# A change to a kernel

A Trainium2 kernel in Tile. Each change is traced through the code before it is run; then its result is given, and at the end why.

## The inputs

From the reference program:

~~~python
D_MODEL = 1024
BATCH = 1
SEQ = 1024
DEPTH = 1
N_MIXERS = 4
HEAD_DIM = 64
N_Q_HEADS = D_MODEL // HEAD_DIM
N_KV_HEADS = 4
GQA_GROUP = N_Q_HEADS // N_KV_HEADS
ATTN_Q_DIM = N_Q_HEADS * HEAD_DIM
ATTN_KV_DIM = N_KV_HEADS * HEAD_DIM
ATTN_IN_DIM = ATTN_Q_DIM + 2 * ATTN_KV_DIM
SWA_WINDOW = 128
SWA_BLOCK = 128
MOBA_BLOCK = 256
MOBA_TOP_K = 3
MOBA_Q_CHUNK = 64
GLA_HEADS = 4
GLA_KEY_DIM = D_MODEL // (2 * GLA_HEADS)
GLA_VAL_DIM = D_MODEL // GLA_HEADS
GLA_GATE_RANK = 16
GLA_GATE_TEMP = 16.0
GLA_IN_DIM = 2 * GLA_HEADS * GLA_KEY_DIM + 2 * GLA_HEADS * GLA_VAL_DIM + GLA_GATE_RANK
HGRN_EXPAND = 128
HGRN_HEADS = D_MODEL // HGRN_EXPAND
HGRN_KEY_DIM = HGRN_EXPAND
HGRN_VAL_DIM = D_MODEL // HGRN_HEADS
HGRN_IN_DIM = 4 * D_MODEL
LIN_CHUNK = 64
D_FF = ((8 * D_MODEL + 3 * 256 - 1) // (3 * 256)) * 256
RMS_EPS = 1e-6
kernel_name = 'hybrid_swa_moba_gla_hgrn2_trunk'
_drawn_inputs = setup_inputs
def setup_inputs(seed: int = 0) -> dict:
    key = jax.random.key(seed)
    ks = jax.random.split(key, 20)
    n_a, n_b, n_c, n_d = [(DEPTH - kind + N_MIXERS - 1) // N_MIXERS for kind in range(N_MIXERS)]
    def normal(k, shape):
        return jax.random.normal(k, shape, jnp.float32)
    def dense(k, shape, fan_in):
        return normal(k, shape) * (fan_in ** -0.5)
    def gain(k, shape):
        return 1.0 + 0.02 * normal(k, shape)
    return {
        'x': normal(ks[0], (BATCH, SEQ, D_MODEL)),
        'norm_mix': gain(ks[1], (DEPTH, D_MODEL)),
        'norm_ffn': gain(ks[2], (DEPTH, D_MODEL)),
        'swa_w_in': dense(ks[3], (n_a, D_MODEL, ATTN_IN_DIM), D_MODEL),
        'swa_sinks': 0.5 * normal(ks[4], (n_a, N_Q_HEADS)),
        'swa_w_out': dense(ks[5], (n_a, ATTN_Q_DIM, D_MODEL), ATTN_Q_DIM),
        'moba_w_in': dense(ks[6], (n_b, D_MODEL, ATTN_IN_DIM), D_MODEL),
        'moba_w_out': dense(ks[7], (n_b, ATTN_Q_DIM, D_MODEL), ATTN_Q_DIM),
        'gla_w_in': dense(ks[8], (n_c, D_MODEL, GLA_IN_DIM), D_MODEL),
        'gla_w_decay_up': dense(ks[9], (n_c, GLA_GATE_RANK, GLA_HEADS * GLA_KEY_DIM), GLA_GATE_RANK),
        'gla_b_decay': 0.1 * normal(ks[10], (n_c, GLA_HEADS * GLA_KEY_DIM)),
        'gla_out_norm': gain(ks[11], (n_c, GLA_VAL_DIM)),
        'gla_w_out': dense(ks[12], (n_c, GLA_HEADS * GLA_VAL_DIM, D_MODEL), GLA_HEADS * GLA_VAL_DIM),
        'hgrn_w_in': dense(ks[13], (n_d, D_MODEL, HGRN_IN_DIM), D_MODEL),
        'hgrn_lb_logits': 0.5 * normal(ks[14], (DEPTH, HGRN_HEADS * HGRN_KEY_DIM)),
        'hgrn_out_norm': gain(ks[15], (n_d, HGRN_VAL_DIM)),
        'hgrn_w_out': dense(ks[16], (n_d, HGRN_HEADS * HGRN_VAL_DIM, D_MODEL), HGRN_HEADS * HGRN_VAL_DIM),
        'ffn_w_gate_up': dense(ks[17], (DEPTH, D_MODEL, 2 * D_FF), D_MODEL),
        'ffn_w_down': dense(ks[18], (DEPTH, D_FF, D_MODEL), D_FF),
        'final_norm': gain(ks[19], (D_MODEL,)),
    }
def setup_inputs(seed=0):
    import zlib
    import numpy as np
    out = dict(_drawn_inputs(seed))
    spreads = {}
    factors = {'norm_mix': 5.393, 'norm_ffn': 3.905, 'final_norm': 22.731, 'swa_sinks': 33.859}
    for name, (base, spread) in spreads.items():
        noise = np.random.default_rng([zlib.crc32(name.encode()), seed]).standard_normal(out[name].shape)
        drawn = base * np.exp(spread * noise) if base else spread * noise
        out[name] = __import__('jax').numpy.asarray(drawn.astype(out[name].dtype))
    for name, factor in factors.items():
        out[name] = (out[name] * factor).astype(out[name].dtype)
    return out
~~~

## The kernel

This version passes the check below.

~~~python
from contextlib import ExitStack
import numpy as np
import concourse.bass as bass
import concourse.tile as tile
from concourse import mybir
from concourse._compat import with_exitstack
from concourse.masks import make_identity
F32 = mybir.dt.float32
F32R = mybir.dt.float32r
AF = mybir.ActivationFunctionType
ALU = mybir.AluOpType
PSUM = bass.MemoryType.PSUM
DRAM = bass.MemoryType.DRAM
P = 128
T = 1024
D = 1024
NT = T // P
NK = D // P
HD = 64
NH = 16
NKV = 4
G = NH // NKV
FF = 2816
NF = FF // P
EPS = 1e-6
NEG = -3.0e38
@with_exitstack
def trunk_kernel(
    ctx: ExitStack,
    tc: tile.TileContext,
    x: bass.AP,
    norm_mix: bass.AP,
    norm_ffn: bass.AP,
    w_in: bass.AP,
    sinks: bass.AP,
    w_out: bass.AP,
    w_gu: bass.AP,
    w_dn: bass.AP,
    norm_fin: bass.AP,
    out: bass.AP,
):
    nc = tc.nc
    x = x[0]
    w_in = w_in[0]
    w_out = w_out[0]
    w_gu = w_gu[0]
    w_dn = w_dn[0]
    out = out[0]
    def f(ap):
        return ap.bitcast(F32)
    def split(hi, lo, src, hi_eng, lo_eng):
        if hi_eng is nc.scalar:
            nc.scalar.activation(hi, src, AF.Copy)
        else:
            hi_eng.tensor_copy(hi, src)
        lo_eng.tensor_tensor(lo, src, f(hi), ALU.subtract)
    const = ctx.enter_context(tc.tile_pool(name="const", bufs=1))
    hpool = ctx.enter_context(tc.tile_pool(name="hpool", bufs=1))
    rows = ctx.enter_context(tc.tile_pool(name="rows", bufs=1, side="right", reuse_waits="tile"))
    wp = ctx.enter_context(tc.tile_pool(name="wp", bufs=3, side="right"))
    dram = ctx.enter_context(tc.tile_pool(name="scratch", bufs=1, space=DRAM))
    psg = ctx.enter_context(tc.tile_pool(name="psum_g", bufs=4, space=PSUM))
    psa = ctx.enter_context(tc.tile_pool(name="psum_a", bufs=4, space=PSUM))
    ident = const.tile([P, P], F32, name="ident")
    small = const.tile([P, 2 + 3 * NH + 8], F32, name="small")
    sink_bc, sink_sc, nslope = (small[:, 2 + i * NH : 2 + (i + 1) * NH] for i in range(3))
    qscale = small[:, 2 + 3 * NH :]
    HH = hpool.tile([P, 4, 2, NK, 2 * P], F32R, name="HH")
    q_dram = [[dram.tile([P, 4, G, P], F32, name=f"qs_{i}_{kv}") for kv in range(NKV)] for i in range(2)]
    x2_dram = [dram.tile([P, D], F32, name=f"x2s_{t}") for t in range(NT)]
    act_dram = [dram.tile([P, T], F32, name=f"act_{c}") for c in range(NF)]
    def hslot(t):
        return HH[:, t // 2], (t % 2) * P
    def o_slot(n, p):
        off = (n % 2) * P
        return HH[:, n // 2, :, p * G : (p + 1) * G, off : off + P]
    def row(name, tag):
        return rows.tile([P, D], F32, tag=tag, name=name, bufs={"xa": 4, "xb": 2, "wbc": 1}[tag])
    def stats(name):
        return rows.tile([P, 4], F32, tag="ssq", name=name, bufs=4)
    class Norm:
        def __init__(self, t, xt, w_row, key):
            self.t, self.xt, self.w_row, self.key = t, xt, w_row, key
        def scale(self, halves=False):
            key = f"{self.key}_{self.t}"
            self.xn = row(f"xn_{key}", "xb")
            ssq = stats(f"ssq_{key}")
            if halves:
                h = D // 2
                nc.scalar.activation(self.xn[:, :h], self.xt[:, :h], AF.Square, accum_out=ssq[:, 0:1])
                nc.vector.scalar_tensor_tensor(
                    self.xn[:, h:], self.xt[:, h:], 1.0, self.xt[:, h:], ALU.mult, ALU.mult, accum_out=ssq[:, 3:4]
                )
                nc.gpsimd.tensor_tensor(ssq[:, 0:1], ssq[:, 0:1], ssq[:, 3:4], ALU.add)
            else:
                nc.scalar.activation(self.xn, self.xt, AF.Square, accum_out=ssq[:, 0:1])
            nc.gpsimd.tensor_scalar(ssq[:, 1:2], ssq[:, 0:1], 1.0 / D, EPS, ALU.mult, ALU.add)
            nc.gpsimd.tensor_tensor(ssq[:, 2:3], ssq[:, 1:2], small[:, 0:1], ALU.pow)
            self.r = ssq[:, 2:3]
        def apply(self, parts=1):
            w = D // parts
            for i in range(parts):
                s = slice(i * w, i * w + w)
                nc.vector.scalar_tensor_tensor(
                    self.xn[:, s], self.xt[:, s], self.r, self.w_row[:, s], ALU.mult, ALU.mult
                )
        def transpose(self):
            self.pts = []
            for b in range(2):
                pt = psa.tile([P, 4, P], F32, tag="a", name=f"pt_{self.key}_{self.t}_{b}")
                for i in range(4):
                    k = 4 * b + i
                    nc.tensor.transpose(pt[:, i, :], self.xn[:, k * P : (k + 1) * P], ident)
                self.pts.append(pt)
        def store(self):
            slot, off = hslot(self.t)
            for b in range(2):
                hi = slot[:, 0, 4 * b : 4 * b + 4, off : off + P]
                lo = slot[:, 1, 4 * b : 4 * b + 4, off : off + P]
                split(hi, lo, self.pts[b], nc.scalar, nc.vector)
    class Weights:
        def __init__(self):
            self.jobs, self.nl, self.ns, self.lo = [], 0, 0, {}
            self.target, self.held = 0, False
        def add(self, key, shape, loader, lo_eng, alloc=None):
            alloc = alloc or (lambda shape, name: wp.tile(shape, F32R, tag="wc", name=name, bufs=3))
            self.jobs.append((key, shape, loader, lo_eng, alloc))
        def load(self, upto):
            while self.nl < min(upto, len(self.jobs)):
                key, shape, loader, _, _ = self.jobs[self.nl]
                raw = wp.tile([P] + shape, F32, tag="raw", name=f"raw_{key}", bufs=3)
                loader(raw)
                self.lo[self.nl] = raw
                self.nl += 1
        def split(self, upto):
            while self.ns < min(upto, len(self.jobs)):
                self.load(self.ns + 1)
                key, shape, _, lo_eng, alloc = self.jobs[self.ns]
                w = alloc([P, 2] + shape, f"wc_{key}")
                split(w[:, 0], w[:, 1], self.lo[self.ns], nc.scalar, lo_eng)
                self.lo[self.ns] = w
                self.ns += 1
                self.load(self.ns + 3)
        def want(self, upto):
            self.target = max(self.target, upto)
            if not self.held:
                self.split(self.target)
        def get(self, i):
            self.split(i + 1)
            return self.lo[i]
    W = Weights()
    def cols(src, c0, cn=P):
        def go(raw):
            nc.sync.dma_start(raw, src[:, c0 : c0 + cn].rearrange("(k p) n -> p k n", p=P))
        return go
    def wo_rows(c, nh, raw):
        p, g = c // G, c % G
        for par in range(2):
            r0 = ((2 * p + par) * G + g) * HD
            nc.sync.dma_start(
                raw[par * HD : (par + 1) * HD],
                w_out[r0 : r0 + 2 * HD, nh * 512 : nh * 512 + 512].rearrange("(c d) n -> d c n", d=HD),
            )
    for half in range(2):
        for i in range(10):
            c0 = D + i * P if i < 2 else (i - 2) * P
            W.add(f"c{half}_{i}", [NK, P], cols(w_in, c0), nc.gpsimd)
    def add_wo(key, c, nh, eng, alloc=None):
        jobs[key, c // 2] = len(W.jobs)
        W.add(f"{key}_{nh}_{c}", [2, 512], lambda raw: wo_rows(c, nh, raw), eng, alloc)
    jobs = {}
    for nh in range(2):
        for c in range(0, 8, 2):
            add_wo(f"o0{nh}", c, nh, nc.gpsimd)
    for key, engs in (("oA", (nc.gpsimd, nc.gpsimd)), ("oB", (nc.vector, nc.gpsimd))):
        for c in range(0, 8, 2):
            for nh in range(2):
                add_wo(f"{key}{nh}", c, nh, engs[nh])
    class Stream:
        def __init__(self, gen):
            self.gen, self.late, self.done = gen, [], False
        def tick(self):
            ready = [e for e in self.late if e[0] <= 0]
            self.late = [[e[0] - 1, e[1]] for e in self.late if e[0] > 0]
            for e in ready:
                e[1]()
        def run(self, n):
            for _ in range(n):
                try:
                    delayed = next(self.gen)
                except StopIteration:
                    self.done = True
                    break
                if delayed:
                    self.late.append([6, delayed])
                self.tick()
        def finish(self):
            while not self.done:
                self.run(1)
            for e in self.late:
                e[1]()
            self.late = []
    def gemm_steps(ps, wc, half, ahead, delayed):
        hh = HH[:, 2 * half : 2 * half + 2]
        n = 0
        for k in range(NK):
            for wl, hl in ((0, 0), (0, 1), (1, 0)):
                nc.tensor.matmul(
                    ps, wc[:, wl, k], hh[:, :, hl, k, :], start=(n == 0), stop=(n == 3 * NK - 1)
                )
                n += 1
                if n == 8:
                    ahead()
                yield delayed if n == 3 * NK else None
    vpool_cm = tc.tile_pool(name="vpool", bufs=1)
    vpool = vpool_cm.__enter__()
    VV = vpool.tile([P, NT, 2, 4, HD], F32R, name="VV")
    kpool_cm = tc.tile_pool(name="kpool", bufs=1, side="right")
    kpool = kpool_cm.__enter__()
    KH = kpool.tile([P, NKV, T], F32R, name="KH")
    KL = kpool.tile([P, NKV, T], F32R, name="KL")
    early_cm = tc.tile_pool(name="early", bufs=1)
    early = early_cm.__enter__()
    new_qst = [lambda name: early.tile([P, 2, 4, P], F32R, tag="qst", name=name, bufs=2)]
    def slope(h):
        return float(np.exp2(np.float32(-8.0 * (h + 1) / NH)))
    def qkv_steps(half):
        for i in range(10):
            ts_ = slice(half * 512, half * 512 + 512)
            j = half * 10 + i
            wc = W.get(j)
            ps = psg.tile([P, 512], F32, tag="g", name=f"pc_{half}_{i}")
            def evac(i=i, ps=ps, ts_=ts_):
                if i < 2:
                    for par in range(2):
                        r = slice(par * HD, par * HD + HD)
                        r2 = slice((1 - par) * HD, (1 - par) * HD + HD)
                        kv = 2 * i + par
                        nc.scalar.activation(KH[r, kv, ts_], ps[r], AF.Copy)
                        nc.vector.tensor_tensor(KL[r, kv, ts_], ps[r], f(KH[r, kv, ts_]), ALU.subtract)
                        nc.sync.dma_start(f(KH[r2, kv, ts_]), f(KH[r, kv, ts_]))
                        nc.sync.dma_start(f(KL[r2, kv, ts_]), f(KL[r, kv, ts_]))
                    return
                kv, gp = (i - 2) // 2, (i - 2) % 2
                qst = new_qst[0](f"qst_{half}_{i}")
                pv = ps.rearrange("p (n q) -> p n q", n=4)
                qsc = qscale[:, i - 2 : i - 1]
                nc.scalar.activation(qst[:, 0], pv, AF.Copy, scale=qsc)
                nc.vector.scalar_tensor_tensor(qst[:, 1], pv, qsc, f(qst[:, 0]), ALU.mult, ALU.subtract)
                for gi in range(2):
                    src = f(qst[gi * HD : (gi + 1) * HD])
                    for hl in range(2):
                        row = hl if kv % 2 == 0 else 1 - hl
                        dst = q_dram[half][kv][row * HD : (row + 1) * HD, :, gp * 2 + gi]
                        nc.sync.dma_start(dst, src[:, hl])
            yield from gemm_steps(ps, wc, half, lambda j=j: W.want(j + 3), evac)
    manual = tc.manual_schedule()
    manual.__enter__()
    xts = {}
    def load_x(t):
        xts[t] = row(f"x_{t}", "xa")
        nc.sync.dma_start(xts[t], x[t * P : (t + 1) * P, :])
    wbc = row("wbc_mix", "wbc")
    wv = early.tile([P, 2, NK, 256], F32R, name="wv")
    wv_raw = [wp.tile([P, 4, 256], F32, tag="raw", name=f"wv_raw_{i}", bufs=3) for i in range(2)]
    def load_wv(k2):
        nc.sync.dma_start(
            wv_raw[k2],
            w_in[k2 * 512 : k2 * 512 + 512, 1280:1536].rearrange("(k p) n -> p k n", p=P),
        )
    load_x(0)
    nc.scalar.dma_start(wbc, norm_mix[0].partition_broadcast(P))
    load_wv(0)
    load_x(1)
    load_wv(1)
    load_x(2)
    load_x(3)
    nc.sync.dma_start(sink_bc, sinks[0].partition_broadcast(P))
    W.load(3)
    make_identity(nc, ident)
    nc.gpsimd.memset(small[:, 0:1], -0.5)
    warm = psa.tile([P, 4, P], F32, tag="a", name="warm")
    for i in range(24):
        nc.tensor.transpose(warm[:, i % 4, :], ident, ident)
    norms = {}
    def wv_hi(k2):
        s = slice(4 * k2, 4 * k2 + 4)
        nc.scalar.activation(wv[:, 0, s], wv_raw[k2], AF.Copy)
    def wv_lo(k2, eng):
        s = slice(4 * k2, 4 * k2 + 4)
        eng.tensor_tensor(wv[:, 1, s], wv_raw[k2], f(wv[:, 0, s]), ALU.subtract)
    vps = {}
    def v_mm(t, part, order):
        slot, off = hslot(t)
        if part == 0:
            vps[t] = psg.tile([P, 4, HD], F32, tag="g", name=f"pv_{t}")
        seq = [(0, hl, 4 * kh + k) for kh in range(2) for hl in range(2) for k in range(4)]
        seq += [(1, 0, k) for k in range(NK)]
        for n, (wl, hl, k) in list(enumerate(seq))[order]:
            nc.tensor.matmul(
                vps[t], slot[:, hl, k, off : off + P], wv[:, wl, k], start=(n == 0), stop=(n == 3 * NK - 1)
            )
    def v_evac(t):
        vt = VV[:, t].rearrange("p a (b c) d -> p a b c d", b=2)
        pv = vps[t].rearrange("p (a b) d -> p a b d", a=2)
        for par in range(2):
            nc.scalar.activation(vt[:, :, par, par, :], pv[:, :, par, :], AF.Copy)
        for par in range(2):
            nc.vector.tensor_tensor(
                vt[:, :, par, 1 - par, :], pv[:, :, par, :], f(vt[:, :, par, par, :]), ALU.subtract
            )
    def n_scale(t, **k):
        norms[t] = Norm(t, xts[t], wbc, "a")
        norms[t].scale(**k)
    n_scale(0, halves=True)
    nc.vector.tensor_copy(wv[:, 0, :4], wv_raw[0])
    norms[0].apply(parts=2)
    load_x(4)
    norms[0].transpose()
    wv_lo(0, nc.gpsimd)
    n_scale(1)
    norms[0].store()
    wv_hi(1)
    norms[1].apply()
    load_x(5)
    wv_lo(1, nc.vector)
    n_scale(2)
    for t in range(1, 4):
        cut = 16 if t == 1 else 12
        v_mm(t - 1, 0, slice(0, cut))
        norms[t].transpose()
        norms[t].store()
        n_scale(t + 2)
        norms[t + 1].apply()
        if t + 5 < NT:
            load_x(t + 5)
        v_mm(t - 1, 1, slice(cut, 24))
        v_evac(t - 1)
        if t > 1:
            W.split(t - 1)
    v_mm(3, 0, slice(0, 24))
    v_evac(3)
    for b in range(8):
        for gi in range(2):
            nc.gpsimd.memset(qscale[gi * HD : (gi + 1) * HD, b : b + 1], HD**-0.5 / slope(2 * b + gi))
    for h in range(NH):
        nc.gpsimd.memset(nslope[:, h : h + 1], -slope(h))
    s0 = Stream(qkv_steps(0))
    for t in range(4, NT):
        s0.run(12)
        norms[t].transpose()
        norms[t].store()
        if t + 2 < NT:
            n_scale(t + 2)
        if t + 1 < NT:
            norms[t + 1].apply()
        s0.run(12)
        v_mm(t, 0, slice(0, 24))
        s0.run(4)
        v_evac(t)
    early_cm.__exit__(None, None, None)
    att_cm = tc.tile_pool(name="att", bufs=2)
    att = att_cm.__enter__()
    new_qst[0] = lambda name: row(name, "xa").bitcast(F32R).rearrange("p (a n q) -> p a n q", a=2, n=4)
    dist = att.tile([P, 2 * P], F32, name="dist", bufs=1)
    junk = att.tile([P, 512], mybir.dt.bfloat16, name="junk", bufs=1)
    def make_tables():
        nc.gpsimd.iota(
            dist, [[-1, 2 * P]], base=P, channel_multiplier=1, allow_small_or_imprecise_dtypes=True
        )
        nc.gpsimd.affine_select(dist, dist, [[-1, 2 * P]], ALU.is_ge, -NEG, base=P, channel_multiplier=1)
        nc.gpsimd.affine_select(dist, dist, [[1, 2 * P]], ALU.is_gt, -NEG, base=0, channel_multiplier=-1)
        for h in range(NH):
            nc.gpsimd.tensor_scalar(
                sink_sc[:, h : h + 1], sink_bc[:, h : h + 1], 1.0 / slope(h), 0.0, ALU.mult, ALU.add
            )
    class Unit:
        def __init__(self, u):
            self.n, self.kv = u // NKV, u % NKV
            self.key = f"{self.n}_{self.kv}"
            self.p, self.par = self.kv // 2, self.kv % 2
            self.rows = slice(self.par * HD, self.par * HD + HD)
            self.orow = slice((1 - self.par) * HD, (1 - self.par) * HD + HD)
            self.b0 = 0 if self.n else P
        def load(self):
            self.qt = att.tile([P, G, P], F32R, tag="qt", name=f"qt_{self.key}", bufs=2)
            nc.sync.dma_start(f(self.qt), q_dram[self.n // 4][self.kv][:, self.n % 4])
        def scores(self):
            n, kv, b0, key = self.n, self.kv, self.b0, self.key
            w0 = max(n - 1, 0) * P
            win = slice(w0, w0 + 2 * P)
            nw = 2 * P - b0
            self.tt = att.tile([P, G, 2 * P], F32, tag="t", name=f"t_{key}", bufs=3)
            self.st = att.tile([P, 6, G], F32, tag="st", name=f"st_{key}", bufs=4)
            st = self.st
            for gp in range(2):
                ps = psa.tile([P, 2, 2 * P], F32, tag="a", name=f"s_{key}_{gp}")
                for i in range(2):
                    g = gp * 2 + i
                    nc.tensor.matmul(ps[:, i], self.qt[:, g], KH[:, kv, win], start=True, stop=False)
                    nc.tensor.matmul(ps[:, i], self.qt[:, g], KL[:, kv, win], start=False, stop=True)
                gs = slice(gp * 2, gp * 2 + 2)
                for i in range(2):
                    g = gp * 2 + i
                    h = kv * G + g
                    nc.vector.tensor_tensor_reduce(
                        self.tt[:, g, b0:], ps[:, i, :nw], dist[:, b0:], scale=1.0,
                        scalar=sink_sc[:, h : h + 1], op0=ALU.subtract, op1=ALU.max, accum_out=st[:, 0, g : g + 1],
                    )
                hs = slice(kv * G + gp * 2, kv * G + gp * 2 + 2)
                nc.vector.tensor_tensor(st[:, 1, gs], st[:, 0, gs], nslope[:, hs], ALU.mult)
        def exps(self):
            st, b0 = self.st, self.b0
            for g in range(G):
                nc.scalar.activation(
                    self.tt[:, g, b0:], self.tt[:, g, b0:], AF.Exp, bias=st[:, 1, g : g + 1],
                    scale=slope(self.kv * G + g),
                    accum_out=st[:, 3, g : g + 1],
                )
            sk = sink_bc[:, self.kv * G : (self.kv + 1) * G]
            nc.gpsimd.tensor_tensor(st[:, 2], sk, st[:, 1], ALU.add)
            nc.scalar.activation(st[:, 4], st[:, 2], AF.Exp)
        def normalise(self):
            st, b0 = self.st, self.b0
            nc.vector.tensor_tensor(st[:, 5], st[:, 3], st[:, 4], ALU.add)
            nc.vector.reciprocal(st[:, 2], st[:, 5])
            for g in range(G):
                nc.gpsimd.tensor_scalar(
                    self.tt[:, g, b0:], self.tt[:, g, b0:], st[:, 2, g : g + 1], 0.0, ALU.mult, ALU.add
                )
        def transpose(self):
            self.pts, self.prs = [], []
            for b in (0, 1) if self.n else (1,):
                pt = psa.tile([P, G, P], F32, tag="a", name=f"pt_{self.key}_{b}")
                for g in range(G):
                    nc.tensor.transpose(pt[:, g], self.tt[:, g, b * P : (b + 1) * P], ident)
                self.pts.append((pt, b))
        def split_p(self):
            for pt, b in self.pts:
                pr = att.tile([P, 2, G, P], F32R, tag="pr", name=f"pr_{self.key}_{b}", bufs=3)
                split(pr[:, 0], pr[:, 1], pt, nc.scalar, nc.vector)
                self.prs.append((pr, self.n - 1 + b))
        def values(self):
            self.po = psa.tile([P, G, P], F32, tag="a", name=f"po_{self.key}")
            cnt = 0
            for pr, blk in self.prs:
                for hl in range(2):
                    nc.tensor.matmul(
                        self.po,
                        VV[:, blk, self.p].rearrange("p (a b) d -> p a b d", a=2)[:, self.par],
                        pr[:, hl],
                        start=(cnt == 0),
                        stop=(cnt == 2 * len(self.prs) - 1),
                    )
                    cnt += 1
        def store_hi(self):
            slot = o_slot(self.n, self.p)
            nc.scalar.activation(slot[self.rows, 0], self.po[self.rows], AF.Copy)
        def store_lo(self):
            slot = o_slot(self.n, self.p)
            rows, orow = self.rows, self.orow
            nc.vector.tensor_tensor(slot[rows, 1], self.po[rows], f(slot[rows, 0]), ALU.subtract)
            nc.vector.tensor_tensor(slot[rows, 1], f(slot[rows, 1]), self.po[orow], ALU.add)
    units = [Unit(u) for u in range(32)]
    make_tables()
    nrun = 0
    while not s0.done:
        s0.run(6)
        if nrun == 4:
            units[0].load()
        nrun += 1
    s0.finish()
    class Queue:
        def __init__(self):
            self.now, self.at = 0, []
        def put(self, when, step):
            self.at.append((self.now + when, len(self.at), step))
        def tick(self):
            self.now += 1
            ready = [e for e in self.at if e[0] <= self.now]
            self.at = [e for e in self.at if e[0] > self.now]
            for e in sorted(ready, key=lambda e: e[:2]):
                e[2]()
        def flush(self):
            while self.at:
                self.tick()
    def v4(ap):
        return ap.rearrange("p (k n) -> p k n", k=4)
    xr, xn, st2 = {}, {}, {}
    def load_rows(t):
        xr[t] = xn[t] = row(f"xr_{t}", "xb" if t in (4, 5) else "xa")
        st2[t] = stats(f"ssq_b_{t}")
        nc.sync.dma_start(xr[t], x[t * P : (t + 1) * P, :])
    def add_x(t, nh, ps):
        s = slice(nh * 512, nh * 512 + 512)
        nc.vector.tensor_tensor(xr[t][:, s], ps, xr[t][:, s], ALU.add)
    def square(t, nh, ps):
        s = slice(nh * 512, nh * 512 + 512)
        nc.scalar.activation(ps if t > 5 else junk, xr[t][:, s], AF.Square, accum_out=st2[t][:, nh : nh + 1])
        if nh:
            nc.scalar.dma_start(x2_dram[t], xr[t])
    def rstd(t):
        st = st2[t]
        nc.gpsimd.tensor_scalar(st[:, 2:3], st[:, 0:1], 1.0 / D, EPS, ALU.mult, ALU.add)
        nc.gpsimd.tensor_scalar(st[:, 3:4], st[:, 1:2], 1.0 / D, st[:, 2:3], ALU.mult, ALU.add)
        nc.gpsimd.tensor_tensor(st[:, 2:3], st[:, 3:4], small[:, 0:1], ALU.pow)
    def apply(t):
        if t > 5:
            xn[t] = row(f"xn_b_{t}", "xa")
        nc.vector.scalar_tensor_tensor(xn[t], xr[t], st2[t][:, 2:3], wbc, ALU.mult, ALU.mult)
    def n_block(j, b):
        lo, up = slice(0, 512), slice(512, 1024)
        rows_, s = {"al": (0, lo), "au": (0, up), "bu": (1, up), 1: (0, lo), 3: (1, lo), 2: (1, up), 4: (0, up)}[b]
        src = t2_rows(j) if b == 2 else xn[2 * j + rows_][:, s]
        n = slice(j * P, j * P + P)
        a_, b_ = slice(0, P), slice(P, 2 * P)
        dst = {
            "al": lambda: HH[:, j, :, :4, a_], "au": lambda: HH[:, j, :, 4:, a_], "bu": lambda: HH[:, j, :, 4:, b_],
            3: lambda: HH[:, j, :, :4, b_], 1: lambda: HT[5][:, :, :, n], 2: lambda: HT[6][:, :, :, n],
            4: lambda: HT[4][:, :, :, n],
        }[b]()
        pt = psa.tile([P, 4, P], F32, tag="a", name=f"pt_b_{j}_{b}")
        for i in range(4):
            nc.tensor.transpose(pt[:, i, :], src[:, i * P : (i + 1) * P], ident)
        nc.scalar.activation(dst[:, 0], pt, AF.Copy)
        lows[j, b] = dst, pt
    lows = {}
    def n_low(j, b):
        dst, pt = lows.pop((j, b))
        nc.vector.tensor_tensor(dst[:, 1], pt, f(dst[:, 0]), ALU.subtract)
    def n_both(j, b):
        n_block(j, b)
        n_low(j, b)
    def t2_rows(j):
        return (xr[6] if j == 3 else xn[2 * j + 1])[:, 512:]
    def n_sum(j, b, eng):
        xa, xb = xn[2 * j], xn[2 * j + 1]
        al, au, bl, bu, t2 = xa[:, :512], xa[:, 512:], xb[:, :512], xb[:, 512:], t2_rows(j)
        dst, p, q = {1: (al, bl, al), 3: (bl, bu, bl), 2: (t2, bu, al), 4: (au, au, t2)}[b]
        eng.tensor_tensor(dst, p, q, ALU.subtract)
    extra = {}
    def att_iter(i, stream, per):
        a, b, c, d = (units[i - k] if 0 <= i - k < 32 else None for k in range(4))
        if i + 1 < 32:
            units[i + 1].load()
        n0 = per // 3
        n1 = (per - n0) // 2
        def more(k):
            for fn in extra.get((i, k), ()):
                fn()
        W.held = True
        if a:
            a.scores()
        if d:
            d.store_lo()
        more(0)
        stream.run(n0)
        if a:
            a.exps()
        if b:
            b.transpose()
        if a:
            a.normalise()
        if b:
            b.split_p()
        more(1)
        W.split(W.target)
        stream.run(n1)
        if c:
            c.values()
            c.store_hi()
        more(2)
        stream.run(per - n0 - n1)
        W.held = False
    s1 = Stream(qkv_steps(1))
    for i in range(16):
        att_iter(i, s1, 15)
    s1.finish()
    def wo_step_mm(pss, wt, half, c, nh, ci):
        p, g = c // G, c % G
        n = 0
        for i in range(4):
            o = o_slot(4 * half + i, p)
            for a, b in ((0, 0), (0, 1), (1, 0)):
                nc.tensor.matmul(
                    pss[i], o[:, a, g], wt[:, b, ci], start=(c == 0 and n % 3 == 0), stop=(c == 7 and n % 3 == 2)
                )
                n += 1
                yield n
    def out0_steps():
        for nh in range(2):
            pss = [psg.tile([P, 512], F32, tag="g", name=f"mo_0_{nh}_{i}") for i in range(4)]
            for c2 in range(4):
                j = 20 + nh * 4 + c2
                wt = W.get(j)
                for ci in range(2):
                    c = 2 * c2 + ci
                    for n in wo_step_mm(pss, wt, 0, c, nh, ci):
                        t = n // 3 - 1
                        if ci == 0 and n == 8:
                            W.want(j + 3)
                        if c == 3 and nh == 0 and n % 3 == 0:
                            load_rows(t)
                        if c == 7 and n % 3 == 0:
                            add_x(t, nh, pss[t])
                            yield lambda t=t, nh=nh, ps=pss[t]: square(t, nh, ps)
                        else:
                            yield None
        load_rows(4)
        load_rows(5)
        pss = [psg.tile([P, 512], F32, tag="g", name=f"mo_1_{i}") for i in range(4)]
        for c2 in range(4):
            for nh in range(2):
                j = 28 + c2 * 2 + nh
                wt = W.get(j)
                for ci in range(2):
                    c = 2 * c2 + ci
                    for i in range(2):
                        o = o_slot(4 + i, c // G)
                        ps = pss[2 * i + nh]
                        for n, (a, b) in enumerate(((0, 0), (0, 1), (1, 0))):
                            nc.tensor.matmul(
                                ps, o[:, a, c % G], wt[:, b, ci],
                                start=(c == 0 and n == 0), stop=(c == 7 and n == 2),
                            )
                            if ci == 0 and i == 1 and n == 1:
                                W.want(j + 3)
                            if c == 7 and n == 2:
                                add_x(4 + i, nh, ps)
                                yield lambda i=i, nh=nh, ps=ps: square(4 + i, nh, ps)
                            else:
                                yield None
    raw_jobs, raws = [], {}
    class Raw:
        n = 0
        @staticmethod
        def load(upto):
            while Raw.n < min(upto, len(raw_jobs)):
                key, go = raw_jobs[Raw.n]
                raws[key] = gp.tile([P, 1024], F32, tag="raw", name="raw_" + "_".join(map(str, key)), bufs=5)
                go(raws[key])
                Raw.n += 1
        @staticmethod
        def done(key):
            raws.pop(key)
            Raw.freed += 1
            Raw.load(Raw.freed + 5)
        freed = 0
    def add_raw_gu(g, kh):
        c0 = (g % 2) * FF + (g // 2) * 2 * P
        def go(raw):
            src = w_gu[kh * 512 : kh * 512 + 512, c0 : c0 + 2 * P]
            nc.sync.dma_start(raw.rearrange("p (k n) -> p k n", k=4), src.rearrange("(k p) n -> p k n", p=P))
        raw_jobs.append((("g", g, kh), go))
    def add_raw_act(c):
        raw_jobs.append((("a", c), lambda raw: nc.sync.dma_start(raw, act_dram[c])))
    def add_raw_dn(c):
        raw_jobs.append((("d", c), lambda raw: nc.sync.dma_start(raw, w_dn[c * P : (c + 1) * P, :])))
    NG = NF
    for g in range(NG):
        add_raw_gu(g, 0)
        add_raw_gu(g, 1)
    for c in range(NF):
        add_raw_act(c)
        add_raw_dn(c)
    s2 = Stream(out0_steps())
    wbc = None
    def ev(i, k, *fns):
        extra.setdefault((i, k), []).extend(fns)
    def load_wbc():
        nonlocal wbc
        wbc = row("wbc_ffn", "wbc")
        nc.sync.dma_start(wbc, norm_ffn[0].partition_broadcast(P))
    def swap_gp():
        nonlocal gp
        kpool_cm.__exit__(None, None, None)
        gp = ctx.enter_context(tc.tile_pool(name="gp", bufs=1, side="right", reuse_waits="tile"))
    gp = None
    ev(17, 0, load_wbc)
    ev(30, 0, lambda: rstd(0), lambda: rstd(1))
    ev(30, 1, lambda: apply(0))
    ev(30, 2, lambda: apply(1))
    ev(31, 0, lambda: rstd(2), lambda: rstd(3))
    ev(31, 1, lambda: apply(2))
    ev(31, 2, lambda: apply(3))
    ev(32, 0, swap_gp, lambda: n_both(0, "al"))
    ev(32, 1, lambda: n_both(0, "au"))
    ev(32, 2, lambda: n_both(0, "bu"))
    ev(33, 0, lambda: n_both(1, "al"))
    ev(33, 1, lambda: n_both(1, "au"), lambda: Raw.load(1))
    ev(33, 2, lambda: n_both(1, "bu"))
    for b in (1, 3, 2, 4):
        ev(33, 1, lambda b=b: n_sum(0, b, nc.gpsimd))
        ev(34, 1, lambda b=b: n_sum(1, b, nc.gpsimd))
    ev(34, 1, lambda: Raw.load(2))
    for i in range(16, 35):
        att_iter(i, s2, 15)
    s2.finish()
    att_cm.__exit__(None, None, None)
    vpool_cm.__exit__(None, None, None)
    ht_cm = tc.tile_pool(name="ht", bufs=1, reuse_waits="tile")
    ht = ht_cm.__enter__()
    HT = {i: ht.tile([P, 2, 4, 512], F32R, name=f"HT{i}") for i in (6, 5, 4)}
    def moving(i, hl, k, j0, j1):
        if i in HT:
            return v4(HT[i][:, hl, k])[:, j0:j1]
        par, k0 = {1: (0, 0), 2: (0, 4), 3: (1, 4), 7: (1, 0)}[i]
        return HH[:, j0:j1, hl, k0 + k, par * P : par * P + P]
    ws_made, ws_pair = 0, None
    W_LAST = len(W.jobs)
    ob_done = 0
    def new_ws(name):
        nonlocal ws_made, ws_pair
        m = ws_made % 9
        ws_made += 1
        if m < 3:
            return wp.tile([P, 2, 4, P], F32R, tag="raw", name=f"ws_{name}", bufs=3)
        if m % 2:
            ws_pair = wp.tile([P, 2, 2, 4, P], F32R, tag="wc", name=f"ws2_{name}", bufs=3)
            return ws_pair[:, 0]
        return ws_pair[:, 1]
    def ws_free(a):
        m = a % 9
        last = a - 9 if m < 3 or m % 2 == 0 else a - 8
        if last >= 0:
            return seq[last] in done
        return W.ns >= W_LAST - 2 + a if a < 3 else ob_done >= W_LAST - 2 + (a - 3) // 2
    order = (1, 6, 5, 7, 2, 4, 3)
    seq = [(0, 6), (0, 1), (0, 5), (0, 4), (1, 1), (1, 5), (0, 2), (0, 7), (0, 3)]
    seq += [(1, i) for i in (6, 2, 7, 4, 3)]
    head = [("h", *seq[i]) for i in range(6)] + [("l", *seq[i]) for i in range(4)]
    head += [("g", 0, 2), ("g", 0, 7), ("l", 1, 1), ("l", 1, 5), ("g", 0, 3)]
    head += [("g", 1, i) for i in (6, 2, 7, 4, 3)]
    for g in range(2, NG):
        seq += [(g, i) for i in order]
        head += [("g", g, i) for i in order]
    ws, sums, done = {}, {}, set()
    def new_sum(g, i):
        sums[g, i] = gp.tile([P, 4, P], F32, tag="sum", name=f"sum_{g}_{i}", bufs=4)
        return sums[g, i]
    def prep(item):
        steps = []
        g, i = item
        name = f"{g}_{i}"
        lk, hk = ("g", g, 0), ("g", g, 1)
        def blk(r, j):
            return v4(raws[lk if r == 0 else hk])[:, :, j * P : j * P + P]
        def tt(i, a, b, op):
            def go():
                x, y = a(), b()
                nc.gpsimd.tensor_tensor(new_sum(g, i), x, y, op)
            made.add((g, i))
            steps.append(go)
        if i in (5, 6) and (g, 1) not in made:
            tt(1, lambda: blk(0, 1), lambda: blk(1, 1), ALU.add)
        if i == 6:
            tt(2, lambda: sums[g, 1], lambda: blk(0, 0), ALU.subtract)
        elif i == 7:
            tt(3, lambda: blk(0, 0), lambda: blk(0, 1), ALU.subtract)
        elif i == 3:
            tt(4, lambda: blk(1, 0), lambda: sums[g, 2], ALU.subtract)
        src = {
            1: lambda: blk(0, 0), 2: lambda: blk(1, 0), 4: lambda: blk(1, 1),
            5: lambda: sums[g, 1], 6: lambda: sums[g, 2], 7: lambda: sums[g, 3], 3: lambda: sums[g, 4],
        }[i]
        def hi():
            ws[item] = w = new_ws(name)
            nc.scalar.activation(w[:, 0], src(), AF.Copy)
        def lo():
            w = ws[item]
            nc.vector.tensor_tensor(w[:, 1], src(), f(w[:, 0]), ALU.subtract)
            if i == 7:
                Raw.done(lk)
            if i == 3:
                Raw.done(hk)
        return steps + [hi, lo]
    made = set()
    nprep = 0
    def prep_more(n, spread):
        nonlocal nprep
        while n and nprep < len(seq) and ws_free(nprep):
            steps = prep(seq[nprep])
            for i, st in enumerate(steps):
                Q.put(1 + i * spread // len(steps), st)
            nprep += 1
            n -= 1
    Q = Queue()
    banks, p1s, us, gates, ups = {}, {}, {}, {}, {}
    def act_tile(g, f_):
        kp, u = g // 2, g % 2
        store = ups if u else gates
        if (kp, f_) not in store:
            store[kp, f_] = row(f"{'up' if u else 'gate'}_{kp}_{f_}", "xb" if u else "xa")
        return store[kp, f_]
    def finish(g, f_, half, ps=None):
        kp, u = g // 2, g % 2
        s = slice(half * 512, half * 512 + 512)
        gate = gates[kp, f_] if u else act_tile(g, f_)
        if u == 0:
            nc.scalar.activation(gate[:, s], gate[:, s] if ps is None else ps, AF.Silu)
            return
        if ps is None:
            nc.gpsimd.tensor_tensor(gate[:, s], gate[:, s], ups[kp, f_][:, s], ALU.mult)
        else:
            nc.vector.tensor_tensor(gate[:, s], gate[:, s], ps, ALU.mult)
        acts[kp, f_] = acts.get((kp, f_), 0) + 1
        if acts[kp, f_] == 2:
            nc.sync.dma_start(act_dram[2 * kp + f_], gate)
    acts = {}
    def after(g, i):
        def p1():
            p1s[g] = gp.tile([P, 512], F32, tag="p1", name=f"p1_{g}", bufs=1)
            nc.scalar.activation(p1s[g], banks[g, "A"], AF.Copy)
        def u(n):
            if n == 0:
                us[g] = row(f"u_{g}", "wbc")
            nc.vector.tensor_tensor(us[g][:, n * 512 : n * 512 + 512], banks[g, "B"], p1s[g], ALU.add)
        def c(bank, n, f_, half):
            dst = act_tile(g, f_)[:, half * 512 : half * 512 + 512]
            nc.vector.tensor_tensor(dst, banks[g, bank], us[g][:, n * 512 : n * 512 + 512], ALU.add)
        if i == 1:
            Q.put(4, p1)
            if g == 0:
                Q.put(6, lambda: u(0))
        elif i == 6:
            if g:
                Q.put(4, lambda: u(0))
        elif i == 7:
            Q.put(4, lambda: u(1))
            Q.put(8, lambda: c("C", 1, 1, 1))
            Q.put(12, lambda: finish(g, 1, 1))
            if g == 0:
                Q.put(13, lambda: c("D", 1, 1, 0))
                Q.put(16, lambda: finish(g, 1, 0))
        elif i == 2:
            Q.put(6, lambda: finish(g, 0, 0, banks[g, "A"]))
        elif i == 4:
            if g:
                Q.put(4, lambda: c("D", 1, 1, 0))
                Q.put(8, lambda: finish(g, 1, 0))
        elif i == 3:
            Q.put(4, lambda: c("C", 0, 0, 1))
            Q.put(8, lambda: finish(g, 0, 1))
    BANK = {1: ("A", psg, "g"), 2: ("A", psg, "g"), 6: ("B", psa, "a"), 7: ("B", psa, "a"),
            5: ("C", psg, "g"), 3: ("C", psg, "g"), 4: ("D", psa, "a")}
    def product(part, g, i):
        letter, pool, tag = BANK[i]
        first = i not in (2, 7, 3)
        if first and part != "l":
            banks[g, letter] = pool.tile([P, 512], F32, tag=tag, name=f"gu_{g}_{letter}")
        ps, w = banks[g, letter], ws[g, i]
        j0, j1 = {"g": (0, 4), "h": (0, 3), "l": (3, 4)}[part]
        n = 0
        for k in range(4):
            for wl, hl in ((0, 0), (0, 1), (1, 0)):
                nc.tensor.matmul(
                    v4(ps)[:, j0:j1], w[:, wl, k], moving(i, hl, k, j0, j1),
                    start=(first and part != "l" and n == 0), stop=(n == 11), skip_group_check=True,
                )
                n += 1
                Q.tick()
    opss = [psg.tile([P, 512], F32, tag="g", name=f"mo_2_{i}") for i in range(4)]
    def o_mm(i, c, nh, wt):
        o = o_slot(6 + i, c // G)
        for n, (a, b) in enumerate(((0, 0), (0, 1), (1, 0))):
            nc.tensor.matmul(
                opss[2 * i + nh], o[:, a, c % G], wt[:, b, c % 2],
                start=(c == 0 and n == 0), stop=(c == 7 and n == 2),
            )
            Q.tick()
    def o_products():
        nonlocal ob_done
        for c2 in range(3):
            for nh in range(2):
                j = 36 + 2 * c2 + nh
                wt = W.get(j)
                for ci in range(2):
                    for i in range(2):
                        o_mm(i, 2 * c2 + ci, nh, wt)
                        if ci == 0 and i == 1:
                            W.want(j + 3)
                ob_done = j + 1
                prep_more(2, 8)
        wts = [W.get(42), W.get(43)]
        for i in range(2):
            for nh in range(2):
                for c in (6, 7):
                    o_mm(i, c, nh, wts[nh])
            prep_more(2, 8)
        ob_done = 44
    def at(when, fn, *a):
        Q.put(when, lambda: fn(*a))
    for j, when in ((0, (2, 6, 10, 14)), (1, (20, 24, 28, 32))):
        for b, w in zip((1, 3, 2, 4), when):
            at(w, n_both, j, b)
    at(1, rstd, 4)
    at(2, rstd, 5)
    at(8, apply, 4)
    at(16, apply, 5)
    at(18, load_rows, 6)
    at(19, load_rows, 7)
    at(24, Raw.load, 3)
    at(44, Raw.load, 4)
    at(64, Raw.load, 5)
    for b, w in (("al", 36), ("au", 40), ("bu", 44), (1, 50), (2, 56), (3, 62), (4, 68)):
        at(w, n_both, 2, b)
    for b, w in ((1, 45), (3, 46), (2, 47), (4, 48)):
        at(w, n_sum, 2, b, nc.vector if b < 3 else nc.gpsimd)
    for i, nh, w in ((0, 0, 80), (0, 1, 86), (1, 0, 92), (1, 1, 98)):
        at(w, add_x, 6 + i, nh, opss[2 * i + nh])
        at(w + 2, square, 6 + i, nh, opss[2 * i + nh])
    at(89, rstd, 6)
    at(101, rstd, 7)
    at(99, apply, 6)
    at(106, apply, 7)
    at(108, n_both, 3, "al")
    at(111, n_both, 3, "au")
    at(119, n_sum, 3, 1, nc.vector)
    at(120, n_block, 3, "bu")
    at(121, n_sum, 3, 3, nc.gpsimd)
    at(121, n_sum, 3, 2, nc.vector)
    at(122, n_low, 3, "bu")
    at(123, n_sum, 3, 4, nc.vector)
    for b, w in ((1, 126), (2, 131), (3, 136), (4, 141)):
        at(w, n_both, 3, b)
    slots = {}
    def h_slot(par, k0):
        return [HH[:, j, :, k0 : k0 + 4, par * P : par * P + P] for j in range(4)]
    slots[1], slots[2], slots[4], slots[5] = h_slot(0, 0), h_slot(0, 4), h_slot(1, 0), h_slot(1, 4)
    def d_steps(c, j):
        key = ("a" if j < 2 else "d", c)
        def src():
            return v4(raws[key][:, (j % 2) * 512 : (j % 2) * 512 + 512])
        def hi():
            if c in (0, 3):
                slots.setdefault(c % 7, []).append(new_ws(f"d_{c}_{j}"))
            nc.scalar.activation(slots[c % 7][j][:, 0], src(), AF.Copy)
        def lo():
            w = slots[c % 7][j]
            nc.vector.tensor_tensor(w[:, 1], src(), f(w[:, 0]), ALU.subtract)
            if j % 2:
                Raw.done(key)
        return [hi, lo]
    D_FIRST = {
        6: ((0, 0),), 5: ((0, 1), (1, 0)), 4: ((0, 2), (1, 1)), 3: ((0, 3), (1, 2)), 2: ((1, 3), (2, 0)),
        1: ((2, 1), (2, 2)), 0: ((2, 3),),
    }
    def d_prep(left):
        for c, j in D_FIRST[left]:
            for i, st in enumerate(d_steps(c, j)):
                Q.put(1 + 3 * i, st)
    o_products()
    for n, item in enumerate(head):
        if Q.now >= 96 + 48:
            prep_more(2, 11)
        product(*item)
        if item[0] != "h":
            done.add(item[1:])
            after(*item[1:])
        left = len(head) - 1 - n
        if left < 7:
            d_prep(left)
    Q.flush()
    ht_cm.__exit__(None, None, None)
    accp = ctx.enter_context(tc.tile_pool(name="accp", bufs=1, reuse_waits="tile"))
    acc = [accp.tile([P, D], F32, name=f"acc_{t}") for t in range(NT)]
    slots[6] = [accp.tile([P, 2, 4, P], F32R, name=f"dx_{i}") for i in range(4)]
    wbc = row("wbc_fin", "wbc")
    for t in range(NT):
        nc.sync.dma_start(acc[t], x2_dram[t])
    nc.sync.dma_start(wbc, norm_fin.partition_broadcast(P))
    fin = {}
    def final_norm(t, nh):
        if nh == 0:
            fin[t] = stats(f"ssq_f_{t}"), row(f"sq_{t}", "xb")
        st, y = fin[t]
        a = acc[t]
        if t < NT - 1:
            if nh == 1:
                nc.scalar.activation(y, a, AF.Square, accum_out=st[:, 0:1])
                nc.gpsimd.tensor_scalar(st[:, 3:4], st[:, 0:1], 1.0 / D, EPS, ALU.mult, ALU.add)
                nc.gpsimd.tensor_tensor(st[:, 2:3], st[:, 3:4], small[:, 0:1], ALU.pow)
                if t > 0:
                    final_store(t - 1)
            return
        s = slice(nh * 512, nh * 512 + 512)
        nc.scalar.activation(row(f"junk_{nh}", "xa")[:, :512], a[:, s], AF.Square, accum_out=st[:, nh : nh + 1])
        if nh == 0:
            nc.gpsimd.tensor_scalar(st[:, 2:3], st[:, 0:1], 1.0 / D, EPS, ALU.mult, ALU.add)
            final_store(t - 1)
        nc.vector.tensor_tensor(y[:, s], a[:, s], wbc[:, s], ALU.mult)
        if nh == 0:
            return
        nc.gpsimd.tensor_scalar(st[:, 3:4], st[:, 1:2], 1.0 / D, st[:, 2:3], ALU.mult, ALU.add)
        nc.gpsimd.tensor_tensor(st[:, 2:3], st[:, 3:4], small[:, 0:1], ALU.pow)
        nc.vector.tensor_scalar(y[:, :512], y[:, :512], st[:, 2:3], None, ALU.mult)
        nc.sync.dma_start(out[t * P : (t + 1) * P, :512], y[:, :512])
        nc.scalar.activation(y[:, 512:], y[:, 512:], AF.Copy, scale=st[:, 2:3])
        nc.scalar.dma_start(out[t * P : (t + 1) * P, 512:], y[:, 512:])
    def final_store(t):
        nc.vector.tensor_tensor(acc[t], acc[t], wbc, ALU.mult)
        nc.scalar.activation(acc[t], acc[t], AF.Copy, scale=fin[t][0][:, 2:3])
        nc.sync.dma_start(out[t * P : (t + 1) * P, :], acc[t])
    ROUNDS = (3, 3, 4, 3, 3, 3, 3)
    c0 = 0
    for r, size in enumerate(ROUNDS):
        cs = range(c0, c0 + size)
        c0 += size
        if r + 1 < len(ROUNDS):
            more = [st for c in range(c0, c0 + ROUNDS[r + 1]) for j in range(4) for st in d_steps(c, j)]
            for i, st in enumerate(more):
                Q.put(1 + i * (48 * size - 8) // len(more), st)
        for t in range(NT):
            for nh in range(2):
                pool, tag = (psg, "g") if nh else (psa, "a")
                ps = pool.tile([P, 512], F32, tag=tag, name=f"d_{r}_{t}_{nh}")
                s = slice(nh * 512, nh * 512 + 512)
                n = 0
                for c in cs:
                    sl = slots[c % 7]
                    a_, d_ = sl[t % 2], sl[2 + nh]
                    for a, b in ((0, 0), (0, 1), (1, 0)):
                        nc.tensor.matmul(
                            v4(ps), a_[:, a, t // 2], d_[:, b],
                            start=(n == 0), stop=(n == 3 * size - 1),
                        )
                        n += 1
                        Q.tick()
                def add(r=r, t=t, nh=nh, s=s, ps=ps):
                    nc.vector.tensor_tensor(acc[t][:, s], ps, acc[t][:, s], ALU.add)
                    if r == len(ROUNDS) - 1:
                        final_norm(t, nh)
                if t == NT - 1 and r == len(ROUNDS) - 1:
                    add()
                else:
                    Q.put(4, add)
    Q.flush()
    manual.__exit__(None, None, None)
_INS = [
    "x", "norm_mix", "norm_ffn", "swa_w_in", "swa_sinks", "swa_w_out", "ffn_w_gate_up", "ffn_w_down", "final_norm",
]
_OUTS = [((1, 1024, 1024), "float32")]
def kernel(**inputs):
    import numpy as _np
    import concourse.bacc as _bacc
    import concourse.tile as _tile
    from concourse import mybir as _mybir
    from concourse.bass_utils import run_bass_kernel_spmd as _run
    nc = _bacc.Bacc("TRN2", target_bir_lowering=False, num_devices=1)
    arrays, args = {}, []
    for name in _INS:
        a = _np.ascontiguousarray(inputs[name])
        arrays[f"in_{name}_dram"] = a
        args.append(nc.dram_tensor(f"in_{name}_dram", a.shape, _mybir.dt.from_np(a.dtype), kind="ExternalInput").ap())
    for i, (shape, dtype) in enumerate(_OUTS):
        dt = _mybir.dt.from_np(_np.dtype(dtype))
        args.append(nc.dram_tensor(f"out_{i}_dram", shape, dt, kind="ExternalOutput").ap())
    with _tile.TileContext(nc) as tc:
        trunk_kernel(tc, *args)
    r = _run(nc, [arrays], core_ids=[0])
    return r.results[0]["out_0_dram"]
~~~

## The check

Each version is built for the chip and then run in the instruction-level simulator with its race detector on. The run must end, and the outputs must be finite and agree with the reference within bounds. A version can fail by a data race, a semaphore race, a deadlock, NaN or inf, wrong values, a read of memory that it has not written, or a refusal by the build. The simulator fills memory that was never written with NaN and refuses most reads of bytes that still belong to an earlier tile. Tile gives a tile its slot at its first write; tiles of one tag take their slots in the order in which the code first writes them, while other ready work may be reordered; a deadlock over slots is found when the kernel is built. The race detector takes semaphore waits and drains, with what follows from them, as order. Queue order serves between TensorE's matmuls and transposes, except in the row-tile case below; on another engine it does not order a compute instruction's write after an earlier compute instruction's read, whatever the distance. It also counts as data races, when nothing orders them, two engines on one PSUM bank and 32-partition quadrant, reads included; two matmuls from different row tiles of one tiling mode into one bank and quadrant; and two Pool instructions in which different Q7 cores both read or both write the same 16 partitions, the cores being counted from each operand's start partition. A wait on an engine's compute instruction covers its earlier compute instructions. Most reads of SBUF or PSUM bytes last written under another tensor's name are refused, padding included.

## Change 1, to the kernel above

~~~diff
--- before.py
+++ after.py
@@ -172,7 +172,7 @@
     for nh in range(2):
         for c in range(0, 8, 2):
             add_wo(f"o0{nh}", c, nh, nc.gpsimd)
-    for key, engs in (("oA", (nc.gpsimd, nc.gpsimd)), ("oB", (nc.vector, nc.gpsimd))):
+    for key, engs in (("oA", (nc.vector, nc.gpsimd)), ("oB", (nc.vector, nc.gpsimd))):
         for c in range(0, 8, 2):
             for nh in range(2):
                 add_wo(f"{key}{nh}", c, nh, engs[nh])
@@ -383,8 +383,12 @@
             self.orow = slice((1 - self.par) * HD, (1 - self.par) * HD + HD)
             self.b0 = 0 if self.n else P
         def load(self):
-            self.qt = att.tile([P, G, P], F32R, tag="qt", name=f"qt_{self.key}", bufs=2)
-            nc.sync.dma_start(f(self.qt), q_dram[self.n // 4][self.kv][:, self.n % 4])
+            if self.kv % 2 == 0:
+                both = row(f"qt_{self.key}", "xb")
+                for u in (self, units[self.n * NKV + self.kv + 1]):
+                    o = u.par * G * P
+                    u.qt = both[:, o : o + G * P].bitcast(F32R).rearrange("p (g q) -> p g q", g=G)
+                    nc.sync.dma_start(f(u.qt), q_dram[u.n // 4][u.kv][:, u.n % 4])
         def scores(self):
             n, kv, b0, key = self.n, self.kv, self.b0, self.key
             w0 = max(n - 1, 0) * P
@@ -466,7 +470,7 @@
     nrun = 0
     while not s0.done:
         s0.run(6)
-        if nrun == 4:
+        if nrun == 8:
             units[0].load()
         nrun += 1
     s0.finish()
@@ -541,8 +545,8 @@
     extra = {}
     def att_iter(i, stream, per):
         a, b, c, d = (units[i - k] if 0 <= i - k < 32 else None for k in range(4))
-        if i + 1 < 32:
-            units[i + 1].load()
+        if i + 2 < 32:
+            units[i + 2].load()
         n0 = per // 3
         n1 = (per - n0) // 2
         def more(k):
@@ -606,8 +610,6 @@
                             yield lambda t=t, nh=nh, ps=pss[t]: square(t, nh, ps)
                         else:
                             yield None
-        load_rows(4)
-        load_rows(5)
         pss = [psg.tile([P, 512], F32, tag="g", name=f"mo_1_{i}") for i in range(4)]
         for c2 in range(4):
             for nh in range(2):
@@ -683,15 +685,16 @@
     ev(31, 0, lambda: rstd(2), lambda: rstd(3))
     ev(31, 1, lambda: apply(2))
     ev(31, 2, lambda: apply(3))
-    ev(32, 0, swap_gp, lambda: n_both(0, "al"))
+    ev(32, 0, lambda: load_rows(4), lambda: load_rows(5), swap_gp, lambda: n_both(0, "al"))
     ev(32, 1, lambda: n_both(0, "au"))
     ev(32, 2, lambda: n_both(0, "bu"))
     ev(33, 0, lambda: n_both(1, "al"))
     ev(33, 1, lambda: n_both(1, "au"), lambda: Raw.load(1))
     ev(33, 2, lambda: n_both(1, "bu"))
     for b in (1, 3, 2, 4):
-        ev(33, 1, lambda b=b: n_sum(0, b, nc.gpsimd))
-        ev(34, 1, lambda b=b: n_sum(1, b, nc.gpsimd))
+        eng = nc.vector if b < 3 else nc.gpsimd
+        ev(33, 1, lambda b=b, eng=eng: n_sum(0, b, eng))
+        ev(34, 1, lambda b=b, eng=eng: n_sum(1, b, eng))
     ev(34, 1, lambda: Raw.load(2))
     for i in range(16, 35):
         att_iter(i, s2, 15)
~~~

### Trace

1. The hunks in order.
   - `oA` jobs with nh = 0 get `nc.vector` for the low part of the weight split (tag `wc`).
   - `Unit.load` drops tag `qt` of pool `att`. It takes one `[P, 1024]` F32 row of tag `xb` (two slots) per pair of units and issues two DMAs.
   - The first load moves from `nrun == 4` to `nrun == 8`.
   - `att_iter` loads unit i+2 instead of i+1.
   - `load_rows(4)` and `load_rows(5)` leave `out0_steps` and go to the front of `ev(32, 0)`.
   - `n_sum` for j = 0 and 1 puts blocks 1 and 2 on VectorE; blocks 3 and 4 stay on Pool.

2. The `oA` split is `lo_eng.tensor_tensor(lo, src, f(hi), ALU.subtract)`. On VectorE it reads `raw` and the ScalarE-written hi half, both in SBUF from partition 0, and writes SBUF. The two SBUF inputs start in one quadrant, so the hang the Trainium skill describes for inputs in different quadrants cannot arise. The ScalarE-to-VectorE order is Tile's, since both touch the tracked tile `w`. Legal and ordered.

3. Which units get a tile? `if self.kv % 2 == 0` makes unit 0 load units 0 and 1, unit 2 load 2 and 3, and so on. The partner is `units[self.n * NKV + self.kv + 1]`; for u = 6 (n = 1, kv = 2) that is index 7. For u = 30 (n = 7, kv = 2) it is 31. `par` is 0 for the even kv and 1 for the odd, so o is 0 or 512, and each half covers 512 floats, 4 by 128. Together they fill the row exactly. Odd units return without doing anything. Unit 1, never loaded by `att_iter` since i + 2 starts at 2, is served by `units[0].load()`. `att_iter(29)` calls unit 31, a no-op; `att_iter(30)` fails the guard. Every `qt` is set.

4. Is the view legal? `both[:, o : o + G * P].bitcast(F32R).rearrange("p (g q) -> p g q", g=G)` has shape `[128, 4, 128]`, the old `qt` shape, and `f(u.qt)` turns it back for the DMA. The element size stays four bytes. `new_qst` builds an F32R view of a `row` in the same way. `row` inside `Unit.load` is the outer function; the integer `row` in `evac` is local to `evac`. Matmul reads `self.qt[:, g]`, bytes written by that unit's own DMA. Names and bytes agree.

5. Is `q_dram` written before the first load? Unit 0 now also reads `q_dram[0][1]`, written by column groups i = 4 and 5. Group i ends at step 24(i+1), so i = 5 ends at step 144. Its evac is appended with delay 6 and fires near step 150. The t loop runs 28 steps four times, 112. In the final loop, `nrun == 8` is seen after nine runs of six, at step 166. The evac with its DMAs is already traced, and Tile sees a write then a read. The stream has 240 steps, so the loop makes 22 trips and `nrun` does reach 8. At the old `nrun == 4`, step 142, it would have been too early; the move covers that.

6. The other loads against `q_dram`. Units 2 and 3 load in `att_iter(0)`, after `s0.finish()`. Half 1 begins with unit 16, loaded in `att_iter(14)`, when s1 has made 14 × 15 = 210 steps; groups up to i = 5 of half 1 fired near 150. Unit 18 loads in `att_iter(16)`, after `s1.finish()`. All are written first.

7. The two `xb` slots. Before attention the tag holds `xn_a_6` and `xn_a_7`, last read by the transposes of t = 6 and 7, earlier in the code than step 166. First trips: pair 0/1 takes one, pair 2/3 the other in `att_iter(0)`. Pair 4/5 loads at the head of `att_iter(2)` and needs pair 0/1 gone; unit 1's last read is `a.scores()` in `att_iter(1)`, already traced. Middle: `att_iter(14)` loads pair 16/17 and needs pair 12/13, last read in `att_iter(13)`. Last: `att_iter(28)` loads 30/31 and needs 26/27, read in `att_iter(27)`. Each wait points to earlier instructions, so no slot cycle. The second DMA of a pair follows the first on the SP queue, whose waits precede it.

8. Does anything else claim `xb` meanwhile? `qst` tiles of half 1 use `xa`, `load_rows(0..3)` use `xa`, and `wbc` has its own tag. Only `load_rows(4)` and `(5)` use `xb`. Had they stayed at step 192 of s2, in `att_iter(28)`, they would have interleaved with the pairs. At `ev(32, 0)` units 28 to 31 have all been scored (`a` is None at i = 32), so rows 4 and 5 take the slots of pairs 28/29 and 30/31.

9. Do rows 4 and 5 arrive before use? `add_x(4 + i, ...)` reads `xr[4]`. In s2 the first part has 2·4·2·12 = 192 steps and the second 96. The first `add_x(4, 0)` is at c2 = 3, nh = 0, ci = 1: 192 + 72 + 6 + 3 = 273. `more(0)` of `att_iter(32)` runs after 16 × 15 = 240 steps. So the names exist and the DMA is traced before; step 273 falls in `att_iter(34)`. `st2[4]` has its first write in the delayed `square`, later than `apply(0)` at (30, 1), so the four `ssq` slots serve.

10. `n_sum` on two engines, j = 0, order 1, 3, 2, 4. VectorE: al = bl − al. Pool: bl = bu − bl, a write after VectorE's read of bl. VectorE: t2 = bu − al, where t2 is bu itself, a write after Pool's read of bu. Pool: au = au − t2, reading VectorE's result. Could Pool's bl write overtake the VectorE read? These are tracked tiles outside any critical section, so Tile records the cross-engine hazard and emits the wait. Values are the same subtractions. Operands are SBUF from partition 0, and each in-place output matches its input exactly, so the partial-overlap warning does not apply.

11. Are the overwritten rows still wanted? `n_both(0, "bu")` transposes bu at (32, 2), before the sums at (33, 1); `n_both(1, "bu")` at (33, 2) precedes (34, 1). The lambdas bind `b` and `eng` as defaults, so the last value does not leak.

12. Space: `att` loses two 2 KiB `qt` slots per partition and no pool grows. PSUM tags are untouched.

13. Weighing: no fault was met. The riskiest new access is the DMA of a query pair into an `xb` slot still read by an earlier pair; `units[i + 2].load()` at the head of the iteration, after the odd unit's `a.scores()` in the one before, closes it. The forecast is that the version passes.

Verdict before the run: it passes the check (chance of passing: 92 in 100).

### Result

The version passed the check. It also gave the right result on a Trainium2 chip.

## Why change 1 passed

A near version produced NaN or inf:

~~~text
NonfiniteError: qs_0_1_79 has 32768 nan elements, 50%
~~~

From that version to this one:

~~~diff
--- before.py
+++ after.py
@@ -471,5 +471,5 @@
     while not s0.done:
         s0.run(6)
-        if nrun == 4:
+        if nrun == 8:
             units[0].load()
         nrun += 1
~~~

The easiest place to break was the first query load. `units[0].load()` now also fetches unit 1, so it reads `q_dram[0][1]`, which column groups i = 4 and 5 write. Each group takes 24 steps, and its `evac` fires six steps after its last matmul: step 126 for i = 4, step 150 for i = 5. The t loop runs 4 × 28 = 112 steps. At `if nrun == 8:` nine runs of six bring the stream to 166, so both stores are already in the code and Tile orders the load behind them.

The near version differs only in `if nrun == 4:`, step 142. Group 4 has then been stored and group 5 has not. The message fits: `qs_0_1_79` is the scratch for half 0, kv 1. The load covers `[:, self.n % 4]`, 128 × 4 × 128 = 65,536 elements, and 32,768 of them are the two `gp` = 1 heads of group 5. The rule comes from the code and the message: a load traced before its producer reads never-written memory, which the simulator fills with NaN.

In the kernel before the change, `nrun == 4` was safe because unit 0 read only `q_dram[0][0]`, complete at step 102.

The trace in hindsight. Step 5 decided the case: it recounted step 150 for group 5, 166 for the new load and 142 for the old one, and said that 142 "would have been too early", which is what the near version's run shows. Step 13 ranked the `xb` slot reuse as riskiest, though the near failure lay in the load's position. The pass settles, for the simulator, the slot order of step 7 and the mixed-engine `n_sum` order of step 10; the chip run gave the right result as well.

To carry over. When a load is widened to fetch a second unit's data, recount the step at which the last producer of that added data is issued, delayed stores included, and check that the load stands after it in the code.
